# A change to a kernel

A Trainium2 kernel in Tile. Each change is traced through the code before it is run; then its result is given, and at the end why.

## The inputs

From the reference program:

~~~python
D_MODEL = 2048
BATCH = 1
SEQ = 256
DEPTH = 1
M_HEADS = 4
M_HEAD_DIM = 256
M_WIDTH = M_HEADS * M_HEAD_DIM
M_CHUNK = 128
CONV_WIDTH = 4
A_HEADS = 8
A_HEAD_DIM = 128
A_WIDTH = A_HEADS * A_HEAD_DIM
MOBA_BLOCK = 256
MOBA_TOPK = 3
Q_BLOCK = 128
ROPE_THETA = 10000.0
D_FF = 4 * D_MODEL
NORM_EPS = 1e-6
SPLITS = (M_WIDTH, M_WIDTH, M_WIDTH, M_WIDTH, M_HEADS, M_HEADS,
          A_WIDTH, A_WIDTH, A_WIDTH, D_MODEL, D_MODEL)
IN_COLS = 4 * M_WIDTH + 2 * M_HEADS + 3 * A_WIDTH + 2 * D_MODEL
kernel_name = 'mlstm_moba_gated_hybrid_block'
_drawn_inputs = setup_inputs
def setup_inputs(seed: int = 0) -> dict:
    key = jax.random.key(seed)
    ks = jax.random.split(key, 16)
    f32 = jnp.float32
    def gain(k, n):
        return 1.0 + 0.05 * jax.random.normal(k, (DEPTH, n), f32)
    def dense(k, fan_in, fan_out):
        return jax.random.normal(k, (DEPTH, fan_in, fan_out), f32) * (fan_in ** -0.5)
    x = jax.random.normal(ks[0], (BATCH, SEQ, D_MODEL), f32)
    positions = jnp.broadcast_to(jnp.arange(SEQ, dtype=jnp.int32), (BATCH, SEQ))
    f_bias = (jnp.linspace(3.0, 6.0, M_HEADS, dtype=f32)[None, :]
              + 0.1 * jax.random.normal(ks[6], (DEPTH, M_HEADS), f32))
    return {
        'x': x,
        'positions': positions,
        'norm_mix_pre': gain(ks[1], D_MODEL),
        'w_in': dense(ks[2], D_MODEL, IN_COLS),
        'conv_w': jax.random.normal(ks[3], (DEPTH, CONV_WIDTH, 2 * M_WIDTH), f32) * (CONV_WIDTH ** -0.5),
        'conv_b': 0.01 * jax.random.normal(ks[4], (DEPTH, 2 * M_WIDTH), f32),
        'i_bias': 0.1 * jax.random.normal(ks[5], (DEPTH, M_HEADS), f32),
        'f_bias': f_bias,
        'mlstm_norm': gain(ks[7], M_WIDTH),
        'w_branch_m': dense(ks[8], M_WIDTH, D_MODEL),
        'w_branch_a': dense(ks[9], A_WIDTH, D_MODEL),
        'w_out': dense(ks[10], D_MODEL, D_MODEL),
        'norm_mix_post': gain(ks[11], D_MODEL),
        'norm_ffn_pre': gain(ks[12], D_MODEL),
        'w_up': dense(ks[13], D_MODEL, D_FF),
        'w_down': dense(ks[14], D_FF, D_MODEL),
        'norm_ffn_post': gain(ks[15], D_MODEL),
    }
def setup_inputs(seed=0):
    import zlib
    import numpy as np
    out = dict(_drawn_inputs(seed))
    spreads = {}
    factors = {'conv_b': 8.0, 'i_bias': 8.0}
    for name, (base, spread) in spreads.items():
        noise = np.random.default_rng([zlib.crc32(name.encode()), seed]).standard_normal(out[name].shape)
        drawn = base * np.exp(spread * noise) if base else spread * noise
        out[name] = __import__('jax').numpy.asarray(drawn.astype(out[name].dtype))
    for name, factor in factors.items():
        out[name] = (out[name] * factor).astype(out[name].dtype)
    return out
~~~

## The kernel

This version passes the check below.

~~~python
from contextlib import ExitStack
import concourse.bass as bass
import concourse.tile as tile
from concourse import mybir
from concourse._compat import with_exitstack
from concourse.masks import make_identity
F32 = mybir.dt.float32
F32R = mybir.dt.float32r
I32 = mybir.dt.int32
AF = mybir.ActivationFunctionType
ALU = mybir.AluOpType
AX = mybir.AxisListType
PSUM = bass.MemoryType.PSUM
P = 128
T = 256
D = 2048
KT = D // P
MH, MD = 4, 256
AH, AD = 8, 128
MW = MH * MD
AW = AH * AD
DFF = 4 * D
GW = (AW + 2 * MH) // 3
FCH = 1024
NCH = DFF // FCH
EPS = 1e-6
BIG = 3.0e38
S_POST, S_FFN, S_MN, S_CW, S_CB, S_BIAS, S_IF, S_N = 0, 16, 32, 40, 104, 120, 128, 129
INV_FREQ = (
    1.0, 0.86596435, 0.7498942, 0.64938164, 0.56234133, 0.48696753, 0.4216965, 0.36517414,
    0.31622776, 0.27384198, 0.23713736, 0.2053525, 0.17782794, 0.15399265, 0.13335215, 0.1154782,
    0.1, 0.08659643, 0.074989416, 0.064938165, 0.05623413, 0.048696753, 0.04216965, 0.03651741,
    0.03162278, 0.027384195, 0.023713736, 0.020535251, 0.017782794, 0.015399265, 0.013335215,
    0.01154782, 0.01, 0.008659643, 0.0074989423, 0.0064938166, 0.0056234132, 0.0048696753,
    0.004216965, 0.0036517414, 0.0031622779, 0.0027384197, 0.0023713738, 0.002053525,
    0.0017782794, 0.0015399265, 0.0013335214, 0.001154782, 0.001, 0.00086596434, 0.0007498942,
    0.00064938166, 0.0005623413, 0.0004869675, 0.0004216965, 0.0003651741, 0.0003162278,
    0.00027384196, 0.00023713738, 0.0002053525, 0.00017782794, 0.00015399265, 0.00013335215,
    0.00011547819,
)
TWO_PI = (6.28125, 0.0019350051879882812, 3.019813448190689e-07, 1.0253376273028358e-11)
INV_2PI = 0.15915494309189535
PI = 3.14159265358979
RND = 1.5 * 2.0 ** 23
def _order():
    o = [("av", g, u) for g in range(3) for u in range(4)]
    for h in range(AH):
        o += [("q", h), ("k", h)]
        if h % 2:
            o.append(("mv", 0, h // 2))
    light = [("mv", 1, u) for u in range(4)] + [("mo", c) for c in range(8)]
    light += [("gm", 0), ("ga", 0), ("gm", 1), ("ga", 1)]
    for h in range(MH):
        for j, n in enumerate(("mq", "mq", "mk", "mk")):
            o += [(n, 2 * h + j % 2), light[4 * h + j]]
    o += [("gm", 2), ("ga", 2), ("gm", 3), ("ga", 3)]
    for c in range(KT):
        o.append(("br", c))
        if c + 4 < KT:
            o += [("gm", c + 4), ("ga", c + 4)]
    return o
@with_exitstack
def tile_hybrid_block(ctx, tc, xT, pos, pre, small, wa, wi, wo, wu, wd, wpost, out):
    nc = tc.nc
    V, S, G, PE = nc.vector, nc.scalar, nc.gpsimd, nc.tensor
    const = ctx.enter_context(tc.tile_pool(name="const", bufs=1))
    wp = ctx.enter_context(tc.tile_pool(name="wp", bufs=1))
    tmp = ctx.enter_context(tc.tile_pool(name="tmp", bufs=2))
    tiny = ctx.enter_context(tc.tile_pool(name="tiny", bufs=4))
    pa = ctx.enter_context(tc.tile_pool(name="pa", bufs=1))
    pb = ctx.enter_context(ExitStack())
    pt = pb.enter_context(tc.tile_pool(name="pt", bufs=1))
    pacc = ctx.enter_context(tc.tile_pool(name="pacc", bufs=5, space=PSUM))
    psm = ctx.enter_context(tc.tile_pool(name="psm", bufs=3, space=PSUM))
    def t256():
        return tmp.tile([P, T], F32, name="t256", tag="t256", bufs=6)
    def acc_tile():
        return pacc.tile([P, 512], F32, name="acc", tag="acc")
    def sm_tile():
        return psm.tile([P, 512], F32, name="sm", tag="sm")
    ident = const.tile([P, P], F32, name="ident")
    ones = const.tile([P, P], F32, name="ones")
    amask = const.tile([P, 384], F32, name="amask")
    mmask = const.tile([P, 384], F32, name="mmask")
    pre_in = const.tile([P, KT], F32, name="pre_in")
    sm_in = const.tile([P, S_N], F32, name="sm_in")
    x = const.tile([P, KT, T], F32, name="x")
    rcol = const.tile([P, 2], F32, name="rcol")
    rbc = const.tile([P, T], F32, name="rbc")
    cosr = pt.tile([P, T], F32, name="cosr")
    sinr = pt.tile([P, T], F32, name="sinr")
    xw = pa.tile([P, KT, 2, T], F32R, name="xw", tag="xw")
    ha = pa.tile([P, AH, 2, T], F32R, name="ha", tag="ha")
    hm = pa.tile([P, 8, 2, T], F32R, name="hm", tag="hm")
    V.memset(ones, 1.0)
    make_identity(nc, ident)
    G.memset(amask, BIG)
    G.memset(mmask, -BIG)
    for c in (0, 2):
        cs = slice(c * P, (c + 1) * P)
        G.affine_select(out=amask[:, cs], in_=amask[:, cs], pattern=[[-1, P]],
                        compare_op=ALU.is_ge, fill=-BIG, base=0, channel_multiplier=1)
        G.affine_select(out=mmask[:, cs], in_=mmask[:, cs], pattern=[[1, P]],
                        compare_op=ALU.is_ge, fill=BIG, base=0, channel_multiplier=-1)
    def keep_warm(n):
        ps = sm_tile()
        for _ in range(n):
            tc.keep_in_program_order(
                PE.matmul(out=ps[:, 0:P], lhsT=ones, rhs=ones, start=True, stop=True))
    def raw_tile():
        return wp.tile([P, 2048], F32, name="raw", tag="raw", bufs=3)
    def load(src):
        raw = raw_tile()
        nc.sync.dma_start(out=raw[:, 0:src.shape[1]], in_=src)
        return raw
    def split(raw, pool=None, half=1024, pieces=1, between=None):
        parts = []
        for h in range(2):
            if pool is None:
                hi = wp.tile([P, 1024], F32R, name="whi", tag="whi", bufs=4)
                lo = wp.tile([P, 1024], F32R, name="wlo", tag="wlo", bufs=4)
            else:
                hi = pool.tile([P, 1024], F32R, name="ehi", tag="ehi", bufs=2)
                lo = pool.tile([P, 1024], F32R, name="elo", tag="elo", bufs=2)
            n = half // pieces
            for i in range(pieces):
                if between:
                    between(h * pieces + i)
                s = slice(i * n, (i + 1) * n)
                r = raw[:, h * half + i * n:h * half + (i + 1) * n]
                S.copy(out=hi[:, s], in_=r)
                V.tensor_tensor(out=lo[:, s], in0=r, in1=hi[:, s].bitcast(F32), op=ALU.subtract)
            parts.append((hi, lo))
        return parts
    def wk(parts, k, n):
        per = 1024 // n
        hi, lo = parts[k // per]
        s = slice((k % per) * n, (k % per + 1) * n)
        return hi[:, s], lo[:, s]
    def mm_feat(accs, units, mov, k0=0, nk=KT, after_k=None):
        for k in range(nk):
            m = mov(k)
            for acc, parts in zip(accs, units):
                hi, lo = wk(parts, k0 + k, P)
                PE.matmul(out=acc[:, 0:2 * T], lhsT=hi, rhs=m, start=k == 0, stop=False)
                PE.matmul(out=acc[:, 0:T], lhsT=lo, rhs=m[:, 0, :], start=False, stop=k == nk - 1)
            if after_k:
                after_k(k)
    def mm_tok(accs, parts, mov, kbase, start, stop, halves=(0, 1), n=512):
        for k, h in [(k, h) for k in range(4) for h in halves]:
            hi, lo = wk(parts, k, n)
            m = mov(kbase + k)
            ts = slice(h * P, (h + 1) * P)
            acc = accs[h][:, 0:n]
            PE.matmul(out=acc, lhsT=m[:, 0, ts], rhs=hi, start=start and k == 0, stop=False)
            PE.matmul(out=acc, lhsT=m[:, 1, ts], rhs=hi, start=False, stop=False)
            PE.matmul(out=acc, lhsT=m[:, 0, ts], rhs=lo, start=False, stop=stop and k == 3)
    def mm_feat_one(acc, parts, mov):
        for k in range(KT):
            m = mov(k)
            hi, lo = wk(parts, k, P)
            PE.matmul(out=acc[:, 0:T], lhsT=hi, rhs=m[:, 0, :], start=k == 0, stop=False)
            PE.matmul(out=acc[:, 0:T], lhsT=hi, rhs=m[:, 1, :], start=False, stop=False)
            PE.matmul(out=acc[:, 0:T], lhsT=lo, rhs=m[:, 0, :], start=False, stop=k == KT - 1)
    def both(acc):
        b = t256()
        S.copy(out=b, in_=acc[:, T:2 * T])
        s = t256()
        V.tensor_tensor(out=s, in0=acc[:, 0:T], in1=b, op=ALU.add)
        return s
    def split_act(dst, src, scale):
        S.activation(out=dst[:, 0, :], in_=src, func=AF.Copy, scale=scale)
        V.scalar_tensor_tensor(out=dst[:, 1, :], in0=src, scalar=scale,
                               in1=dst[:, 0, :].bitcast(F32), op0=ALU.mult, op1=ALU.subtract)
    def newton(dst, y, v, n):
        a = tiny.tile([P, n], F32, name="rs_a", tag="rs_a")
        V.scalar_tensor_tensor(out=a, in0=y, scalar=-0.5, in1=y, op0=ALU.mult, op1=ALU.mult)
        V.tensor_tensor(out=a, in0=a, in1=v, op=ALU.mult)
        V.scalar_tensor_tensor(out=dst, in0=a, scalar=1.5, in1=y, op0=ALU.add, op1=ALU.mult)
    def rsqrt(dst, v, n):
        i = tiny.tile([P, n], I32, name="rs_i", tag="rs_i")
        y = tiny.tile([P, n], F32, name="rs_y", tag="rs_y")
        V.tensor_single_scalar(out=i, in_=v.bitcast(I32), scalar=1, op=ALU.logical_shift_right)
        V.tensor_scalar(out=y.bitcast(I32), in0=i, scalar1=-1.0, scalar2=float(0x5F3759DF),
                        op0=ALU.mult, op1=ALU.add)
        for it in range(3):
            newton(dst if it == 2 else y, y, v, n)
    def rsqrt_act(dst, v, n, between=None):
        y = tiny.tile([P, n], F32, name="rs_y", tag="rs_y")
        S.activation(out=y, in_=v, func=AF.Sqrt)
        if between:
            between()
        V.reciprocal(out=y, in_=y)
        newton(dst, y, v, n)
    def col_stats(col, sq, root):
        ps = sm_tile()
        for h in range(2):
            for i, q in enumerate(sq):
                tc.keep_in_program_order(
                    PE.matmul(out=ps[:, 2 * h:2 * h + 2], lhsT=q[:, h * P:(h + 1) * P],
                              rhs=ones[:, 0:2], start=i == 0, stop=i == len(sq) - 1))
        v = tiny.tile([P, 2], F32, name="cs_v", tag="cs_v")
        V.tensor_scalar(out=v, in0=ps[:, 0:4].rearrange("p (h t) -> p h t", t=2)[:, :, 0],
                        scalar1=1.0 / D, scalar2=EPS, op0=ALU.mult, op1=ALU.add)
        root(col, v, 2)
    def bc_row(dst, col):
        ps = sm_tile()
        for h in range(2):
            PE.matmul(out=ps[:, h * P:(h + 1) * P], lhsT=col[:, h:h + 1].to_broadcast([P, P]),
                      rhs=ident, start=True, stop=True)
        S.copy(out=dst, in_=ps[:, 0:T])
    sq = tmp.tile([P, T], F32, name="sq", tag="sq", bufs=1)
    def add_square(k, src):
        if k == 0:
            S.activation(out=sq, in_=src, func=AF.Square)
        else:
            q = t256()
            S.activation(out=q, in_=src, func=AF.Square)
            V.tensor_tensor(out=sq, in0=sq, in1=q, op=ALU.add)
    def x_stats(n):
        for k in range(4 * n, 4 * n + 4):
            add_square(k, x[:, k])
        if n == 3:
            col_stats(rcol, [sq], rsqrt)
            bc_row(rbc, rcol)
    def rope_tables():
        p_i = tmp.tile([P, T], I32, name="p_i", tag="t256", bufs=6)
        nc.sync.dma_start(out=p_i, in_=pos.partition_broadcast(P))
        ang, k, kh, kl = t256(), t256(), t256(), t256()
        V.tensor_copy(out=ang, in_=p_i)
        V.tensor_scalar(out=ang, in0=ang, scalar1=sm_in[:, S_IF:S_IF + 1], scalar2=None,
                        op0=ALU.mult)
        V.tensor_scalar(out=k, in0=ang, scalar1=INV_2PI, scalar2=RND, op0=ALU.mult, op1=ALU.add)
        V.tensor_scalar(out=k, in0=k, scalar1=-RND, scalar2=None, op0=ALU.add)
        V.tensor_scalar(out=kh, in0=k, scalar1=RND * 4096, scalar2=-RND * 4096, op0=ALU.add,
                        op1=ALU.add)
        V.tensor_tensor(out=kl, in0=k, in1=kh, op=ALU.subtract)
        for c in TWO_PI:
            V.scalar_tensor_tensor(out=ang, in0=kh, scalar=-c, in1=ang, op0=ALU.mult, op1=ALU.add)
            V.scalar_tensor_tensor(out=ang, in0=kl, scalar=-c, in1=ang, op0=ALU.mult, op1=ALU.add)
        for dst, sh in ((sinr, 0.0), (cosr, PI / 2)):
            a, w = k, kh
            V.tensor_scalar(out=a, in0=ang, scalar1=sh, scalar2=None, op0=ALU.add)
            V.tensor_scalar(out=w, in0=a, scalar1=PI, scalar2=-2 * PI, op0=ALU.is_gt, op1=ALU.mult)
            V.tensor_tensor(out=a, in0=a, in1=w, op=ALU.add)
            V.tensor_scalar(out=a, in0=a, scalar1=-PI, scalar2=PI, op0=ALU.max, op1=ALU.min)
            S.activation(out=dst, in_=a, func=AF.Sin)
            V.tensor_tensor(out=dst, in0=dst, in1=rbc, op=ALU.mult)
        V.tensor_scalar(out=sinr[64:128], in0=sinr[64:128], scalar1=-1.0, scalar2=None,
                        op0=ALU.mult)
    av = pt.tile([P, 2, AW], F32, name="av", tag="t8k", bufs=1)
    mv = pt.tile([P, 2, MH, MD + 2], F32, name="mv", tag="mv", bufs=1)
    V.memset(mv[:, :, :, MD:MD + 2], 1.0)
    def t384(name):
        return pt.tile([P, 384], F32, name=name, tag="t384", bufs=4)
    def rope(acc):
        s = both(acc)
        o = pt.tile([P, T], F32, name="qka", tag="qka", bufs=4)
        r = t256()
        V.tensor_tensor(out=r[0:64], in0=s[64:128], in1=sinr[64:128], op=ALU.mult)
        V.tensor_tensor(out=r[64:128], in0=s[0:64], in1=sinr[0:64], op=ALU.mult)
        V.tensor_tensor(out=o, in0=s, in1=cosr, op=ALU.mult)
        V.tensor_tensor(out=o, in0=o, in1=r, op=ALU.add)
        return o
    def attend(h, q, k):
        ps = sm_tile()
        PE.matmul(out=ps[:, 0:P], lhsT=q[:, 0:P], rhs=k[:, 0:P], start=True, stop=True)
        PE.matmul(out=ps[:, P:3 * P], lhsT=q[:, P:T], rhs=k, start=True, stop=True)
        s = t384("att_s")
        V.tensor_tensor(out=s, in0=ps[:, 0:384], in1=amask, op=ALU.min)
        m = tiny.tile([P, 2], F32, name="att_m", tag="att_m")
        V.reduce_max(out=m[:, 0:1], in_=s[:, 0:P], axis=AX.X)
        V.reduce_max(out=m[:, 1:2], in_=s[:, P:3 * P], axis=AX.X)
        scale = float(AD) ** -0.5
        V.tensor_scalar(out=m, in0=m, scalar1=-scale, scalar2=None, op0=ALU.mult)
        p = t384("att_p")
        z = tiny.tile([P, 2], F32, name="att_z", tag="att_z")
        S.activation(out=p[:, 0:P], in_=s[:, 0:P], func=AF.Exp, bias=m[:, 0:1], scale=scale,
                     accum_out=z[:, 0:1])
        S.activation(out=p[:, P:384], in_=s[:, P:384], func=AF.Exp, bias=m[:, 1:2], scale=scale,
                     accum_out=z[:, 1:2])
        V.reciprocal(out=z, in_=z)
        S.activation(out=p[:, 0:P], in_=p[:, 0:P], func=AF.Copy, scale=z[:, 0:1])
        S.activation(out=p[:, P:384], in_=p[:, P:384], func=AF.Copy, scale=z[:, 1:2])
        pp = sm_tile()
        for b in range(3):
            PE.transpose(out=pp[:, b * P:(b + 1) * P], in_=p[:, b * P:(b + 1) * P], identity=ident)
        pT = t384("att_pT")
        S.copy(out=pT, in_=pp[:, 0:384])
        po = sm_tile()
        cs = slice(h * AD, (h + 1) * AD)
        PE.matmul(out=po[:, 0:T], lhsT=av[:, 0, cs], rhs=pT[:, 0:T], start=True, stop=False)
        PE.matmul(out=po[:, P:T], lhsT=av[:, 1, cs], rhs=pT[:, T:384], start=False, stop=True)
        S.copy(out=ha[:, h, 0, :], in_=po[:, 0:T])
        V.tensor_tensor(out=ha[:, h, 1, :], in0=po[:, 0:T], in1=ha[:, h, 0, :].bitcast(F32),
                        op=ALU.subtract)
    gr = pt.tile([4, 512], F32, name="gr")
    rows = pt.tile([4, 384], F32, name="rows")
    gtmp = pt.tile([4, 512], F32, name="gtmp")
    rc = pt.tile([P, 4, 4], F32, name="rc")
    so = {}
    def gates(pg):
        g = pt.tile([P, 2, 8], F32, name="g")
        for h in range(2):
            V.scalar_tensor_tensor(out=g[:, h, :], in0=pg[h][:, GW - 8:GW], scalar=rcol[:, h:h + 1],
                                   in1=sm_in[:, S_BIAS:S_BIAS + 8], op0=ALU.mult, op1=ALU.add)
        pr = sm_tile()
        for j in range(2):
            for h in range(2):
                PE.matmul(out=pr[0:4, (2 * j + h) * P:(2 * j + h + 1) * P],
                          lhsT=g[:, h, 4 * j:4 * j + 4], rhs=ident, start=True, stop=True)
        V.tensor_copy(out=gr, in_=pr[0:4, :])
        li, f = gr[:, 0:T], gr[:, T:2 * T]
        a, b = gtmp[:, 0:T], gtmp[:, T:2 * T]
        S.activation(out=a, in_=f, func=AF.Abs)
        S.activation(out=a, in_=a, func=AF.Exp, scale=-1.0)
        S.activation(out=a, in_=a, func=AF.Ln, bias=1.0)
        V.scalar_tensor_tensor(out=f, in0=f, scalar=0.0, in1=a, op0=ALU.min, op1=ALU.subtract)
        for h in range(2):
            hs = slice(h * P, (h + 1) * P)
            V.tensor_tensor_scan(out=b[:, hs], data0=ones[0:4, :], data1=f[:, hs], initial=0.0,
                                 op0=ALU.mult, op1=ALU.add)
        V.tensor_tensor(out=li, in0=li, in1=b, op=ALU.subtract)
        m0, m1 = rows[:, 0:P], rows[:, 2 * P:3 * P]
        V.tensor_tensor_scan(out=m0, data0=li[:, 0:P], data1=li[:, 0:P], initial=0.0,
                             op0=ALU.max, op1=ALU.max)
        mp = pt.tile([4, 1], F32, name="mp")
        V.tensor_tensor(out=mp, in0=b[:, P - 1:P], in1=m0[:, P - 1:P], op=ALU.add)
        V.tensor_tensor_scan(out=m1, data0=li[:, P:T], data1=li[:, P:T], initial=mp,
                             op0=ALU.max, op1=ALU.max)
        V.tensor_scalar(out=rows[:, P:2 * P], in0=m1, scalar1=b[:, P - 1:P], scalar2=None,
                        op0=ALU.subtract)
        V.tensor_tensor(out=f[:, 0:P], in0=b[:, 0:P], in1=m0, op=ALU.add)
        V.tensor_tensor(out=f[:, P:T], in0=b[:, P:T], in1=m1, op=ALU.add)
        pc = sm_tile()
        for j in range(4):
            PE.matmul(out=pc[:, 4 * j:4 * j + 4], lhsT=gr[:, j * P:(j + 1) * P],
                      rhs=ident[0:4, 0:4], start=True, stop=True)
        V.tensor_copy(out=rc[:, 0:2].rearrange("p a b -> p (a b)"), in_=pc[:, 0:8])
        S.activation(out=rc[:, 2:4].rearrange("p a b -> p (a b)"), in_=pc[:, 8:16], func=AF.Exp,
                     scale=-1.0)
    def conv(cb, dst, acc):
        s = both(acc)
        m = pt.tile([P, T + 4], F32, name="cv_m", tag="cv_m", bufs=2)
        V.memset(m[:, 0:4], 0.0)
        V.tensor_tensor(out=m[:, 4:], in0=s, in1=rbc, op=ALU.mult)
        o = t256()
        w = sm_in[:, S_CW + 4 * cb:S_CW + 4 * cb + 4]
        S.activation(out=o, in_=m[:, 1:T + 1], func=AF.Identity, scale=w[:, 0:1],
                     bias=sm_in[:, S_CB + cb:S_CB + cb + 1])
        for j in range(1, 4):
            V.scalar_tensor_tensor(out=o, in0=m[:, 1 + j:T + 1 + j], scalar=w[:, j:j + 1], in1=o,
                                   op0=ALU.mult, op1=ALU.add)
        t = t256()
        S.activation(out=t, in_=o, func=AF.Tanh, scale=0.5)
        V.scalar_tensor_tensor(out=dst, in0=t, scalar=1.0, in1=o, op0=ALU.add, op1=ALU.mult)
    def mo_post(c, acc):
        if c == 0:
            so["t"] = pt.tile([P, 8, T], F32, name="sig_o", tag="t8k", bufs=1)
        s = both(acc)
        V.tensor_tensor(out=s, in0=s, in1=rbc, op=ALU.mult)
        S.activation(out=so["t"][:, c], in_=s, func=AF.Tanh, scale=0.5)
    def mlstm(h, qk):
        pbc = sm_tile()
        PE.matmul(out=pbc[:, 0:384], lhsT=ident[0:4, h:h + 1].to_broadcast([4, P]), rhs=rows,
                  start=True, stop=True)
        e = t384("ml_e")
        V.scalar_tensor_tensor(out=e[:, 0:T], in0=pbc[:, 0:T], scalar=rc[:, 0, h:h + 1],
                               in1=mmask[:, 0:T], op0=ALU.subtract, op1=ALU.max)
        V.scalar_tensor_tensor(out=e[:, T:384], in0=pbc[:, T:384], scalar=rc[:, 1, h:h + 1],
                               in1=mmask[:, T:384], op0=ALU.subtract, op1=ALU.max)
        S.activation(out=e, in_=e, func=AF.Exp, scale=-1.0)
        ps = sm_tile()
        for d in range(2):
            PE.matmul(out=ps[:, 0:T], lhsT=qk[:, 2 + d, 0:P], rhs=qk[:, d, :], start=d == 0,
                      stop=d == 1)
        for d in range(2):
            PE.matmul(out=ps[:, T:384], lhsT=qk[:, 2 + d, P:T], rhs=qk[:, d, P:T], start=d == 0,
                      stop=d == 1)
        s = t384("ml_s")
        V.scalar_tensor_tensor(out=s, in0=ps[:, 0:384], scalar=0.25 * MD ** -0.5, in1=e,
                               op0=ALU.mult, op1=ALU.mult)
        hn = pt.tile([P, 2, MD + 2], F32, name="hn", tag="hn", bufs=2)
        p0 = sm_tile()
        PE.matmul(out=p0[:, 0:MD + 2], lhsT=s[:, 0:P], rhs=mv[:, 0, h, :], start=True, stop=True)
        S.copy(out=hn[:, 0], in_=p0[:, 0:MD + 2])
        p1 = sm_tile()
        PE.matmul(out=p1[:, 0:MD + 2], lhsT=s[:, P:T], rhs=mv[:, 0, h, :], start=True, stop=False)
        PE.matmul(out=p1[:, 0:MD + 2], lhsT=s[:, T:384], rhs=mv[:, 1, h, :], start=False, stop=True)
        S.copy(out=hn[:, 1], in_=p1[:, 0:MD + 2])
        den = hn[:, :, MD]
        d = tiny.tile([P, 2], F32, name="ml_d", tag="ml_d")
        V.scalar_tensor_tensor(out=d, in0=den, scalar=-1.0, in1=den, op0=ALU.mult, op1=ALU.max)
        V.tensor_tensor(out=d, in0=d, in1=rc[:, 2:4, h], op=ALU.max)
        V.reciprocal(out=d, in_=d)
        v = tiny.tile([P, 2], F32, name="ml_v", tag="ml_v")
        for t in range(2):
            j = t256()
            S.activation(out=j, in_=hn[:, t, 0:MD], func=AF.Square, scale=d[:, t:t + 1],
                         accum_out=v[:, t:t + 1])
        V.tensor_scalar(out=v, in0=v, scalar1=1.0 / MD, scalar2=EPS, op0=ALU.mult, op1=ALU.add)
        r = tiny.tile([P, 2], F32, name="ml_r", tag="ml_r")
        rsqrt(r, v, 2)
        V.tensor_tensor(out=r, in0=r, in1=d, op=ALU.mult)
        for t in range(2):
            S.activation(out=hn[:, t, 0:MD], in_=hn[:, t, 0:MD], func=AF.Copy,
                         scale=r[:, t:t + 1])
        return hn
    def mlstm_out(h, hn):
        for vt in range(2):
            c = 2 * h + vt
            pT = sm_tile()
            for t in range(2):
                PE.transpose(out=pT[:, t * P:(t + 1) * P], in_=hn[:, t, vt * P:(vt + 1) * P],
                             identity=ident)
            y, z = t256(), t256()
            S.activation(out=y, in_=pT[:, 0:T], func=AF.Copy,
                         scale=sm_in[:, S_MN + c:S_MN + c + 1])
            V.scalar_tensor_tensor(out=z, in0=so["t"][:, c], scalar=1.0, in1=y, op0=ALU.add,
                                   op1=ALU.mult)
            split_act(hm[:, c], z, 0.5)
    steps = []
    def feat_step(src, mov, post, after_k=None):
        st = {}
        def mm(units):
            st["a"] = [acc_tile() for _ in units]
            mm_feat(st["a"], units, mov, after_k=after_k)
        steps.append((src if isinstance(src, list) else [src], mm, lambda: post(*st["a"])))
    def xmov(k):
        return xw[:, k]
    tok_acc = {}
    def tok_step(src, name, grp, u, evac, n=512):
        def mm(units):
            if u == 0:
                tok_acc[name] = [acc_tile(), acc_tile()]
            mm_tok(tok_acc[name], units[0], xmov, 4 * u, u == 0, u == 3, n=n)
        def post():
            if u == 3:
                for h in range(2):
                    evac(grp, h, tok_acc[name][h])
        steps.append(([src], mm, post))
    def av_evac(grp, h, acc):
        n = min(GW, AW - grp * GW)
        S.activation(out=av[:, h, grp * GW:grp * GW + n], in_=acc[:, 0:n], func=AF.Copy,
                     scale=rcol[:, h:h + 1])
        if grp == 2:
            pg.append(acc)
    def mv_evac(grp, h, acc):
        for j in range(2):
            S.activation(out=mv[:, h, 2 * grp + j, 0:MD], in_=acc[:, j * MD:(j + 1) * MD],
                         func=AF.Copy, scale=rcol[:, h:h + 1])
    gt = {}
    mg = {}
    pool = {}
    pg = []
    first_av = []
    qka = {}
    qkm = {}
    heads = {}
    def gate_post(name, acc):
        s = both(acc)
        V.tensor_tensor(out=s, in0=s, in1=rbc, op=ALU.mult)
        g = pa.tile([P, T], F32, name="gt", tag="gt", bufs=8)
        S.activation(out=g, in_=s, func=AF.Tanh, scale=0.5)
        gt[name] = g
    def branch_step(src, c):
        st = {}
        def mm(units):
            st["a"], st["m"] = acc_tile(), acc_tile()
            mm_feat([st["a"]], units, lambda k: ha[:, k], k0=0, nk=8)
            mm_feat([st["m"]], units, lambda k: hm[:, k], k0=8, nk=8)
        def post():
            if c == 0:
                pb.close()
                pool["mg"] = pb.enter_context(tc.tile_pool(name="pmg", bufs=1))
            y = []
            for n in "am":
                s = both(st[n])
                V.scalar_tensor_tensor(out=s, in0=gt.pop(("g" + n, c)), scalar=1.0, in1=s,
                                       op0=ALU.add, op1=ALU.mult)
                y.append(s)
            V.tensor_tensor(out=y[0], in0=y[0], in1=y[1], op=ALU.add)
            if c % 2 == 0:
                mg[c // 2] = pool["mg"].tile([P, 2, 2, T], F32R, name=f"mg{c // 2}")
            split_act(mg[c // 2][:, c % 2], y[0], 0.5)
        steps.append(([src], mm, post))
    def conv_post(n, c, acc):
        h, j = c // 2, c % 2 + (2 if n == "mk" else 0)
        if j == 0:
            qkm[h] = pt.tile([P, 4, T], F32, name="qkm", tag="qkm", bufs=2)
        conv(c + (8 if n == "mk" else 0), qkm[h][:, j], acc)
        if j == 3:
            heads[h] = mlstm(h, qkm.pop(h))
    def rope_post(n, h, acc):
        qka[n] = rope(acc)
        if n == "k":
            attend(h, qka.pop("q"), qka.pop("k"))
    def then(f, *args):
        src, mm, post = steps[-1]
        def both_posts():
            post()
            f(*args)
        steps[-1] = (src, mm, both_posts)
    for i, (n, *a) in enumerate(_order()):
        if n == "av":
            evac = av_evac if a[0] == 2 else (lambda g, h, acc: first_av.append((g, h, acc)))
            tok_step(wa[i], n, a[0], a[1], evac, n=GW)
            if 2 < 4 * a[0] + a[1] < 7:
                then(x_stats, 4 * a[0] + a[1] - 3)
            if a == [1, 3]:
                then(lambda: [av_evac(*f) for f in first_av])
            if a == [2, 0]:
                then(rope_tables)
            if a == [2, 3]:
                then(lambda: gates(pg))
        elif n == "mv":
            tok_step(wi[i - 12], n, a[0], a[1], mv_evac)
        elif n in ("q", "k"):
            feat_step(wi[i - 12], xmov, lambda acc, n=n, h=a[0]: rope_post(n, h, acc))
        elif n == "mo":
            feat_step(wi[i - 12], xmov, lambda acc, c=a[0]: mo_post(c, acc))
        elif n in ("mq", "mk"):
            feat_step(wi[i - 12], xmov, lambda acc, n=n, c=a[0]: conv_post(n, c, acc))
        elif n in ("gm", "ga"):
            feat_step(wi[i - 12], xmov, lambda acc, n=n, c=a[0]: gate_post((n, c), acc))
        else:
            branch_step(wi[i - 12], a[0])
        done = {("mo", 1): 0, ("mo", 5): 1, ("ga", 0): 2, ("ga", 2): 3}.get((n, *a))
        if done is not None:
            then(lambda h=done: mlstm_out(h, heads.pop(h)))
    late = {}
    def mgmov(k):
        return mg[k // 2][:, k % 2]
    def mix_post(c, acc):
        if c == 0:
            late["mixw"] = pa.tile([P, KT, T], F32, name="mixw", tag="ha")
        s = both(acc)
        S.activation(out=late["mixw"][:, c], in_=s, func=AF.Copy,
                     scale=sm_in[:, S_POST + c:S_POST + c + 1])
        add_square(c, s)
        if c == 0:
            S.activation(out=tiny.tile([P, 2], F32, name="warm", tag="warm"), in_=sq[:, 0:2],
                         func=AF.Sqrt)
    def last_mix():
        acc, c = late["acc"], KT - 1
        q = t256()
        S.activation(out=q, in_=acc[:, 0:T], func=AF.Square)
        S.activation(out=late["mixw"][:, c], in_=acc[:, 0:T], func=AF.Copy,
                     scale=sm_in[:, S_POST + c:S_POST + c + 1])
        keep_warm(3)
        col_stats(rcol, [sq, q], rsqrt_act)
        keep_warm(6)
        bc_row(rbc, rcol)
        keep_warm(6)
    def residual():
        mixw = late["mixw"]
        hw = late["hw"] = pa.tile([P, KT, 2, T], F32R, name="hw", tag="xw")
        pin = tc.keep_in_program_order
        for k in range(KT + 3):
            if k < KT:
                pin(V.tensor_tensor(out=mixw[:, k], in0=mixw[:, k], in1=rbc, op=ALU.mult))
            if 0 < k <= KT:
                j = k - 1
                pin(V.tensor_tensor(out=x[:, j], in0=x[:, j], in1=mixw[:, j], op=ALU.add))
                S.activation(out=hw[:, j, 0], in_=x[:, j], func=AF.Copy,
                             scale=sm_in[:, S_FFN + j:S_FFN + j + 1])
                late["sq", j] = t256()
                S.activation(out=late["sq", j], in_=x[:, j], func=AF.Square)
            if k > 2:
                j = k - 3
                pin(V.scalar_tensor_tensor(
                    out=hw[:, j, 1], in0=x[:, j], scalar=sm_in[:, S_FFN + j:S_FFN + j + 1],
                    in1=hw[:, j, 0].bitcast(F32), op0=ALU.mult, op1=ALU.subtract))
    for c in range(KT - 1):
        feat_step(wo[c], mgmov, lambda acc, c=c: mix_post(c, acc))
    def mm_last(units):
        late["acc"] = acc_tile()
        mm_feat_one(late["acc"], units[0], mgmov)
    steps.append(([wo[KT - 1]], mm_last, last_mix))
    def open_mlp():
        pb.close()
        pool["f"] = pb.enter_context(tc.tile_pool(name="pf", bufs=1))
        x1 = late["x1"] = pa.tile([P, 2, D], F32, name="x1", tag="ha")
        late["y"] = pa.tile([P, 2, D], F32, name="y", tag="hm")
        late["wp"] = pool["f"].tile([P, D], F32, name="wp_bc")
        nc.sync.dma_start(out=late["wp"], in_=wpost.partition_broadcast(P))
        late["ssq"] = pool["f"].tile([P, 2, 4], F32, name="ssq")
        for k0 in range(0, KT, 4):
            for h in range(2):
                ps = sm_tile()
                for j in range(4):
                    PE.transpose(out=ps[:, j * P:(j + 1) * P], in_=x[:, k0 + j, h * P:(h + 1) * P],
                                 identity=ident)
                S.copy(out=x1[:, h, k0 * P:(k0 + 4) * P], in_=ps)
    ut = {}
    def up_post(j, i, acc):
        s = both(acc)
        V.tensor_tensor(out=s, in0=s, in1=rbc, op=ALU.mult)
        r = t256()
        V.scalar_tensor_tensor(out=r, in0=s, scalar=0.0, in1=s, op0=ALU.max, op1=ALU.mult)
        if i % 4 == 0:
            ut[j, i // 4] = pool["f"].tile([P, 4, 2, T], F32R, name="ut", tag="ut", bufs=4)
        split_act(ut[j, i // 4][:, i % 4], r, 1.0)
    def x1_squares(k):
        if k == 0:
            late["ss"] = [sm_tile(), sm_tile()]
        q = late.pop(("sq", k))
        for h in range(2):
            PE.matmul(out=late["ss"][h][:, 0:2], lhsT=q[:, h * P:(h + 1) * P], rhs=ones[:, 0:2],
                      start=k == 0, stop=k == KT - 1)
    def first_up(*accs):
        v = tiny.tile([P, 2], F32, name="cs_v", tag="cs_v")
        for h in range(2):
            V.tensor_scalar(out=v[:, h:h + 1], in0=late["ss"][h][:, 0:1], scalar1=1.0 / D,
                            scalar2=EPS, op0=ALU.mult, op1=ALU.add)
        rsqrt_act(rcol, v, 2)
        bc_row(rbc, rcol)
        open_mlp()
        for i, acc in enumerate(accs):
            up_post(0, i, acc)
    def hmov(k):
        return late["hw"][:, k]
    def down_step(j, e, v):
        def mm(units):
            if v == 0:
                tok_acc["d"] = [acc_tile(), acc_tile()]
            mm_tok(tok_acc["d"], units[0], umov(j), 4 * v, v == 0, v == 1)
        def post():
            if v == 0:
                return
            y = late["y"]
            es = slice(e * 512, (e + 1) * 512)
            for h in range(2):
                if j == 0:
                    S.copy(out=y[:, h, es], in_=tok_acc["d"][h])
                elif j < NCH - 1:
                    V.tensor_tensor(out=y[:, h, es], in0=tok_acc["d"][h], in1=y[:, h, es],
                                    op=ALU.add)
                else:
                    last_sum(h, e, tok_acc["d"][h])
                    last_scale(h, e)
        steps.append(([wd[8 * j + 2 * e + v]], mm, post))
    def umov(j):
        return lambda k: ut[j, k // 4][:, k % 4]
    def last_sum(h, e, acc):
        y = late["y"][:, h, e * 512:(e + 1) * 512]
        add = V.tensor_tensor(out=y, in0=acc, in1=y, op=ALU.add)
        q = pool["f"].tile([P, 512], F32, name="q512", tag="q512", bufs=1)
        S.activation(out=q, in_=y, func=AF.Square, accum_out=late["ssq"][:, h, e:e + 1])
        return add
    def last_scale(h, e):
        es = slice(e * 512, (e + 1) * 512)
        y = late["y"][:, h, es]
        V.tensor_tensor(out=y, in0=y, in1=late["wp"][:, es], op=ALU.mult)
    def last_step():
        j, e = NCH - 1, 3
        def mm(units):
            late["acc"] = [acc_tile(), acc_tile()]
            for h in range(2):
                for v in range(2):
                    mm_tok(late["acc"], units[v], umov(j), 4 * v, v == 0, v == 1, halves=(h,))
        def post():
            x1, y = late["x1"], late["y"]
            pin = tc.keep_in_program_order
            es = slice(e * 512, (e + 1) * 512)
            part, v, r, yw = [], [], [], []
            for h in range(2):
                p = tiny.tile([P, 1], F32, name="f_p", tag="f_p")
                V.reduce_sum(out=p, in_=late["ssq"][:, h, 0:3], axis=AX.X)
                V.tensor_scalar(out=p, in0=p, scalar1=1.0 / D, scalar2=EPS, op0=ALU.mult,
                                op1=ALU.add)
                part.append(p)
                v.append(tiny.tile([P, 1], F32, name="f_v", tag="f_v"))
                r.append(tiny.tile([P, 1], F32, name="f_r", tag="f_r"))
                yw.append(pool["f"].tile([P, 512], F32, name=f"yw{h}"))
            def total(h):
                pin(last_sum(h, e, late["acc"][h]))
                pin(V.tensor_tensor(out=yw[h], in0=y[:, h, es], in1=late["wp"][:, es],
                                    op=ALU.mult))
            def rstd(h, between):
                pin(V.tensor_scalar(out=v[h], in0=late["ssq"][:, h, 3:4], scalar1=1.0 / D,
                                    scalar2=part[h], op0=ALU.mult, op1=ALU.add))
                rsqrt_act(r[h], v[h], 1, between)
            def write(h, b):
                bs = slice(b * 512, (b + 1) * 512)
                src = yw[h] if b == e else y[:, h, bs]
                pin(V.scalar_tensor_tensor(out=x1[:, h, bs], in0=src, scalar=r[h],
                                           in1=x1[:, h, bs], op0=ALU.mult, op1=ALU.add))
                nc.sync.dma_start(out=out[h * P:(h + 1) * P, bs], in_=x1[:, h, bs])
            total(0)
            rstd(0, lambda: None)
            write(0, 0)
            total(1)
            write(0, 1)
            rstd(1, lambda: write(0, 2))
            for b in range(4):
                write(1, b)
            write(0, 3)
        steps.append(([wd[8 * j + 6], wd[8 * j + 7]], mm, post))
    for j in range(NCH + 1):
        for i in range(8 if j < NCH else 0):
            if j == 0 and i < 3:
                if i == 0:
                    feat_step([wu[0], wu[1], wu[2]], hmov, first_up, after_k=x1_squares)
            else:
                feat_step(wu[8 * j + i], hmov, lambda a, j=j, i=i: up_post(j, i, a))
        for e in range(4 if j > 0 else 0):
            if j == NCH and e == 3:
                last_step()
                break
            for v in range(2):
                down_step(j - 1, e, v)
    def start_load(i, raw):
        for q in range(4):
            k = 4 * i + q
            nc.sync.dma_start(out=x[:, k:k + 1], in_=xT[:, k:k + 1])
            if k == 0:
                nc.scalar.dma_start(out=pre_in, in_=pre)
            nc.sync.dma_start(out=raw[:, q * GW:(q + 1) * GW], in_=wa[i, :, q * GW:(q + 1) * GW])
    def split_x(k):
        split_act(xw[:, k], x[:, k], pre_in[:, k:k + 1])
    keep_warm(8)
    raws = {}
    units = {}
    for i in range(len(steps) + 1):
        if i < len(steps):
            src = steps[i][0]
            if i < 4:
                if i == 3:
                    nc.sync.dma_start(out=sm_in, in_=small)
                raws[i] = raw_tile()
                start_load(i, raws[i])
                units[i] = [split(raws.pop(i), half=2 * GW, pieces=2,
                                   between=lambda q, i=i: split_x(4 * i + q))]
            elif len(src) < 3:
                units[i] = [split(load(s), half=s.shape[1] // 2) for s in src]
            else:
                third = split(load(src[2]), pool["mg"])
                _, mm, post = steps[i - 1]
                mm(units.pop(i - 1))
                post()
                units[i] = [split(load(s)) for s in src[:2]] + [third]
                residual()
                continue
        if i and i - 1 in units:
            _, mm, post = steps[i - 1]
            mm(units.pop(i - 1))
            post()
def _layout(inputs):
    import numpy as np
    def a(n):
        return np.asarray(inputs[n])
    w = a("w_in")[0]
    o = np.cumsum([0, MW, MW, MW, MW, MH, MH, AW, AW, AW, D, D])
    def feat(m):
        k, c = m.shape
        return m.reshape(k // P, P, c // P, P).transpose(2, 1, 0, 3).reshape(c // P, P, k)
    def tok(m, n=512):
        k, c = m.shape
        return (m.reshape(k // 512, 4, P, c // n, n).transpose(3, 0, 2, 1, 4)
                .reshape(-1, P, 4 * n))
    mq, mk, mv, mo, mi, mf, aq, ak, av, gm, ga = (w[:, o[i]:o[i + 1]] for i in range(11))
    br = np.concatenate([feat(a("w_branch_a")[0]), feat(a("w_branch_m")[0])], axis=2)
    wa = tok(np.concatenate([av, mi, mf], axis=1), GW)
    units = {"mv": tok(mv).reshape(2, 4, P, 2048),
             "q": feat(aq), "k": feat(ak), "mq": feat(mq), "mk": feat(mk), "mo": feat(mo),
             "gm": feat(gm), "ga": feat(ga), "br": br}
    wi = np.stack([units[n][tuple(i)] for n, *i in _order()[12:]])
    wd = a("w_down")[0]
    wd = np.concatenate([tok(wd[j * FCH:(j + 1) * FCH]) for j in range(NCH)])
    def col(v):
        return v.reshape(-1, P).T
    cw = a("conv_w")[0].reshape(4, 16, P).transpose(2, 1, 0).reshape(P, 64)
    bias = np.broadcast_to(np.concatenate([a("i_bias")[0], a("f_bias")[0]]), (P, 8))
    invf = np.array(INV_FREQ * 2, np.float32)[:, None]
    small = np.concatenate(
        [col(a("norm_mix_post")[0]), col(a("norm_ffn_pre")[0]),
         col(a("mlstm_norm")[0]), cw, col(a("conv_b")[0]), bias, invf], axis=1)
    xT = a("x")[0].reshape(T, KT, P).transpose(2, 1, 0)
    arrays = [xT, a("positions")[0], col(a("norm_mix_pre")[0]), small, wa, wi, feat(a("w_out")[0]),
              feat(a("w_up")[0]), wd, a("norm_ffn_post")[0]]
    return [np.ascontiguousarray(v) for v in arrays]
_NAMES = ("xT", "pos", "pre", "small", "wa", "wi", "wo", "wu", "wd", "wpost")
def kernel(**inputs):
    import numpy as _np
    import concourse.bacc as _bacc
    import concourse.tile as _tile
    from concourse import mybir as _mybir
    from concourse.bass_utils import run_bass_kernel_spmd as _run
    nc = _bacc.Bacc("TRN2", target_bir_lowering=False, num_devices=1)
    arrays, args = {}, []
    for name, v in zip(_NAMES, _layout(inputs)):
        arrays[f"in_{name}_dram"] = v
        args.append(nc.dram_tensor(f"in_{name}_dram", v.shape, _mybir.dt.from_np(v.dtype),
                                   kind="ExternalInput").ap())
    args.append(nc.dram_tensor("out_0_dram", (T, D), F32, kind="ExternalOutput").ap())
    with _tile.TileContext(nc, schedule_with_timeline_sim=True) as tc:
        tile_hybrid_block(tc, *args)
    r = _run(nc, [arrays], core_ids=[0])
    return _np.asarray(r.results[0]["out_0_dram"]).reshape(1, T, D)
~~~

## The check

Each version is built for the chip and then run in the instruction-level simulator with its race detector on. The run must end, and the outputs must be finite and agree with the reference within bounds. A version can fail by a data race, a semaphore race, a deadlock, NaN or inf, wrong values, a read of memory that it has not written, or a refusal by the build. The simulator fills memory that was never written with NaN and refuses most reads of bytes that still belong to an earlier tile. Tile gives a tile its slot at its first write; tiles of one tag take their slots in the order in which the code first writes them, while other ready work may be reordered; a deadlock over slots is found when the kernel is built.

## Change 1, to the kernel above

~~~diff
--- before.py
+++ after.py
@@ -20,7 +20,7 @@
 MW = MH * MD
 AW = AH * AD
 DFF = 4 * D
-GW = (AW + 2 * MH) // 3
+GW, GS = (512, 260, 260), (0, 512, 772)
 FCH = 1024
 NCH = DFF // FCH
 EPS = 1e-6
@@ -302,7 +302,7 @@
     def gates(pg):
         g = pt.tile([P, 2, 8], F32, name="g")
         for h in range(2):
-            V.scalar_tensor_tensor(out=g[:, h, :], in0=pg[h][:, GW - 8:GW], scalar=rcol[:, h:h + 1],
+            V.scalar_tensor_tensor(out=g[:, h, :], in0=pg[h][:, GW[2] - 8:GW[2]], scalar=rcol[:, h:h + 1],
                                    in1=sm_in[:, S_BIAS:S_BIAS + 8], op0=ALU.mult, op1=ALU.add)
         pr = sm_tile()
         for j in range(2):
@@ -440,8 +440,8 @@
                     evac(grp, h, tok_acc[name][h])
         steps.append(([src], mm, post))
     def av_evac(grp, h, acc):
-        n = min(GW, AW - grp * GW)
-        S.activation(out=av[:, h, grp * GW:grp * GW + n], in_=acc[:, 0:n], func=AF.Copy,
+        n = min(GW[grp], AW - GS[grp])
+        S.activation(out=av[:, h, GS[grp]:GS[grp] + n], in_=acc[:, 0:n], func=AF.Copy,
                      scale=rcol[:, h:h + 1])
         if grp == 2:
             pg.append(acc)
@@ -503,13 +503,13 @@
         steps[-1] = (src, mm, both_posts)
     for i, (n, *a) in enumerate(_order()):
         if n == "av":
-            evac = av_evac if a[0] == 2 else (lambda g, h, acc: first_av.append((g, h, acc)))
-            tok_step(wa[i], n, a[0], a[1], evac, n=GW)
-            if 2 < 4 * a[0] + a[1] < 7:
-                then(x_stats, 4 * a[0] + a[1] - 3)
-            if a == [1, 3]:
+            evac = av_evac if a[0] else (lambda g, h, acc: first_av.append((g, h, acc)))
+            tok_step(wa[i, :, 0:4 * GW[a[0]]], n, a[0], a[1], evac, n=GW[a[0]])
+            if 1 <= 4 * a[0] + a[1] < 5:
+                then(x_stats, 4 * a[0] + a[1] - 1)
+            if a == [1, 0]:
                 then(lambda: [av_evac(*f) for f in first_av])
-            if a == [2, 0]:
+            if a == [1, 1]:
                 then(rope_tables)
             if a == [2, 3]:
                 then(lambda: gates(pg))
@@ -716,7 +716,8 @@
             nc.sync.dma_start(out=x[:, k:k + 1], in_=xT[:, k:k + 1])
             if k == 0:
                 nc.scalar.dma_start(out=pre_in, in_=pre)
-            nc.sync.dma_start(out=raw[:, q * GW:(q + 1) * GW], in_=wa[i, :, q * GW:(q + 1) * GW])
+            nc.sync.dma_start(out=raw[:, q * 512:(q + 1) * 512],
+                              in_=wa[i, :, q * 512:(q + 1) * 512])
     def split_x(k):
         split_act(xw[:, k], x[:, k], pre_in[:, k:k + 1])
     keep_warm(8)
@@ -730,7 +731,7 @@
                     nc.sync.dma_start(out=sm_in, in_=small)
                 raws[i] = raw_tile()
                 start_load(i, raws[i])
-                units[i] = [split(raws.pop(i), half=2 * GW, pieces=2,
+                units[i] = [split(raws.pop(i), pieces=2,
                                    between=lambda q, i=i: split_x(4 * i + q))]
             elif len(src) < 3:
                 units[i] = [split(load(s), half=s.shape[1] // 2) for s in src]
@@ -761,7 +762,10 @@
                 .reshape(-1, P, 4 * n))
     mq, mk, mv, mo, mi, mf, aq, ak, av, gm, ga = (w[:, o[i]:o[i + 1]] for i in range(11))
     br = np.concatenate([feat(a("w_branch_a")[0]), feat(a("w_branch_m")[0])], axis=2)
-    wa = tok(np.concatenate([av, mi, mf], axis=1), GW)
+    ag = np.concatenate([av, mi, mf], axis=1)
+    wa = np.zeros((12, P, 2048), np.float32)
+    for g in range(3):
+        wa[4 * g:4 * g + 4, :, :4 * GW[g]] = tok(ag[:, GS[g]:GS[g] + GW[g]], GW[g])
     units = {"mv": tok(mv).reshape(2, 4, P, 2048),
              "q": feat(aq), "k": feat(ak), "mq": feat(mq), "mk": feat(mk), "mo": feat(mo),
              "gm": feat(gm), "ga": feat(ga), "br": br}
~~~

### Trace

1. The hunks, in order.
   - Constants: `GW` becomes the tuple (512, 260, 260), with offsets `GS` = (0, 512, 772).
   - `gates`: the slice of `pg[h]` becomes columns 252:260 of a PSUM `acc`.
   - `av_evac`: destination columns in `av` come from `GS`, the count from `GW[grp]`.
   - Step loop: groups 1 and 2 evacuate directly; the source is `wa[i, :, 0:4 * GW[a[0]]]`; `x_stats` follows steps 1..4; the deferred evacuation follows step 4; `rope_tables` follows step 5.
   - `start_load`: raw columns are 512 per q.
   - First four splits: `half` is the default 1024, `pieces=2`.
   - `_layout`: `wa` is a zero array (12, 128, 2048), filled per group.

2. Column arithmetic. The old width was (1024 + 8) // 3 = 344, three times 1032. The new widths sum to 512 + 260 + 260 = 1032, and 772 + 260 = 1032. For `av_evac`, group 0 has n = min(512, 1024) = 512, columns 0:512. Group 1 has n = min(260, 512) = 260, columns 512:772. Group 2 has n = min(260, 252) = 252, columns 772:1024. Every one of the 1024 value columns of `av` is written once. The gate columns 1024:1032 of `ag` land at 252:260 of group 2, which is what `gates` reads. This closes.

3. Host layout. `tok` on a (2048, 260) matrix reshapes to (4, 4, 128, 1, 260), transposes to (1, 4, 128, 4, 260), and gives (4, 128, 1040). It fits `wa[4 * g:4 * g + 4, :, :1040]`. Group 0 gives (4, 128, 2048). Within a row, the block for local k starts at 260·k, or 512·k in group 0.

4. Steps 0..3. `start_load` writes raw 0:512, 512:1024, 1024:1536 and 1536:2048, four DMAs covering all 2048 columns. `split` has half 1024 and n = 512, so `hi[:, 0:512]` and `hi[:, 512:1024]` are written in both halves. `between` is called with 0..3, so all four x blocks are split. In `wk` with n = 512, per = 2: k = 0,1 use part 0 and k = 2,3 use part 1, at 0:512 and 512:1024. The output is 512 fp32, exactly one bank; the Trainium skill's PSUM page states that limit for one matmul output. Group 0 closes.

5. Is a PSUM slot missing while group 0 waits? At step 3 the two accs go into `first_av`. Step 4 takes two more from `pacc`, four of five bufs. The post of step 4 runs `x_stats(3)`, which writes `rcol`, and then `av_evac` for group 0, which reads it. The nesting in `then` keeps that order. Group 2 starts at step 8, after those are released. No cycle appears.

6. Statistics and rope. After step 1 `x_stats(0)` reads x blocks 0..3, and after step 4 `x_stats(3)` reads 12..15, loaded at step 3. `rope_tables` follows step 5, so `rbc` was written at step 4, and `sm_in` was loaded at i = 3. Its `t256` demand is the same: `p_i` plus four. Writers precede readers.

7. Group 1, first trip, step 4. `load(s)` has `s.shape[1]` = 1040, so raw 0:1040 is written. The split is `split(load(s), half=s.shape[1] // 2)`, half = 520, pieces = 1, so n = 520. Part 0 gets `hi[:, 0:520]` from raw 0:520 (local k = 0 and 1). Part 1 gets `hi[:, 0:520]` from raw 520:1040 (k = 2 and 3). `lo` has the same ranges. Columns 520:1024 of all four tiles are not written.

8. Does the reader agree on two blocks per part? `mm_tok` calls `wk(parts, k, n)` with n = 260, and `wk` computes `per = 1024 // n`. 1024 // 260 = 3, whereas 1024 // 344 was 2 and 1024 // 512 is 2. The trips:
   - k = 0: part 0, 0:260. Written, right block.
   - k = 1: part 0, 260:520. Written, right block.
   - k = 2: 2 // 3 = 0, so part 0, columns 520:780. No line wrote those in this tile.
   - k = 3: 3 // 3 = 1, 3 % 3 = 0, so part 1, columns 0:260, which hold block 2.

   The suspicion stays open into a failure: k = 2 reads bytes outside what `S.copy` and the subtraction wrote.

9. What lies in those bytes? Tag `whi` has four slots. Steps 0..3 made eight `whi` tiles, all written over 0:1024. The tile of step 4, part 0, is the ninth and takes a slot already used by a tile of an earlier step. Columns 520:780 therefore still belong to that earlier tile, and the simulator refuses such a read. `wlo` is in the same position. The operand is `rhs=hi` with `acc = accs[h][:, 0:260]`, so the shapes are legal and nothing in them stops the build. The slice 520:780 lies inside the 1024-column tile, so it is no bounds fault of the tile.

10. Middle and last trips. Steps 5..7 and 8..11 use the same 1040-column source and n = 260, so each repeats the k = 2 read. Had the bytes been accepted, k = 3 would also multiply x block 3 by weight block 2, giving wrong values for `av` columns 512:1024 and for the gates.

11. Other users of `wk`. `mm_feat` uses n = 128, per = 8, with halves of 1024. `mv` and the down projection use n = 512. They agree with their splits.

12. Weighing. The host layout, group 0, the PSUM slots and the moved statistics close. The `per = 1024 // n` mismatch is certain on every schedule, because it depends only on constants. It is first met at step 4, k = 2, h = 0, as a read of columns still owned by an earlier tile. The wrong blocks at k = 3 come later. The forecast is a refused read in the simulator.

Verdict before the run: it reads memory that it has not written, or goes out of bounds (chance of passing: 2 in 100).

### Result

The version read memory that it had not written, or went out of bounds.

~~~text
RuntimeError: Attempt to read data for sbuf tensor whi_345 (id: 55) accessed memory that's potentially conflicting with
  - whi_223 (line 120, id: 38)
~~~

## Trying a fix

Step 8 found this fault, and step 9 named its owner: `whi_345` is read at columns 520:780, bytes that still belong to `whi_223`, the tile to which line 120 is attached. The repair gives `wk` two blocks per part for every token width.

~~~diff
--- before.py
+++ after.py
@@ -134,5 +134,5 @@
         return parts
     def wk(parts, k, n):
-        per = 1024 // n
+        per = 8 if n == P else 2
         hi, lo = parts[k // per]
         s = slice((k % per) * n, (k % per + 1) * n)
~~~

With `per` at 2 for n = 260, local k = 0 to 3 reads part 0 and then part 1, each at 0:260 and 260:520, exactly the written columns. For n = 128 and n = 512 the values stay 8 and 2. No tile is added, so space is unchanged. What remains is a hidden fault in the earlier `rope_tables` or the deferred evacuation; four of five `pacc` slots and five of six `t256` slots make that unlikely. Chance of passing: 92 in 100.

The patched version passed the check.

The run confirms that `wk` with two blocks per part passes the check, together with the earlier `rope_tables` and the direct evacuation of groups 1 and 2; the patched version was not run on a chip. The patch cures the fault, adds no order and gives up no part of the change. It is one line, so the run tests it alone.

## Why change 1 failed

The rule that decides the case is that most reads may touch only columns their own tile has written; it comes from the stated check. What protected these lines before was the arithmetic: 1024 // 344 is 2, as is 1024 // 512, so `wk` agreed with the two blocks per part that `split` makes. A chip would be harmed too, by the code's arithmetic: k = 2 would multiply stale weights and k = 3 would take block 2 (not run).

The trace in hindsight. The forecast was right, and by the right cause. Step 8 decided it, with the written columns from step 7. Step 9 recounts well: four steps with two `whi` tiles each make eight, so the ninth takes a used slot of the four.
Step 6 recounts correctly too: with `x_stats, 4 * a[0] + a[1] - 1`, `x_stats(0)` follows step 1 and `x_stats(3)` follows step 4. The failing run settles that such a read is refused, but prints no instruction, so that it was the k = 2 matmul of step 4 is likely. The patched version passed, which bears out the PSUM slots of step 5 and the moved statistics of step 6. The k = 3 error of step 10 was not seen by itself.

To carry over. When a change gives a tiled weight a new width, recompute every index helper that derives blocks per part by integer division, and compare it with the columns the split really writes.
